# A change to a kernel

A Trainium2 kernel in raw Bass. Each change is traced through the code before it is run; then its result is given, and at the end why.

## The inputs

From the reference program:

~~~python
D_MODEL = 1024
BATCH = 1
SEQ = 256
DEPTH = 1
DEC_BATCH = 8
DEC_SEQ = 16
PAST_LEN = 512
CHUNK = 64
DK_A = 128
DV_A = 128
H_A = (D_MODEL // 2) // DV_A
QK_A = H_A * DK_A
V_A = H_A * DV_A
QKV_A = 2 * QK_A + V_A
CONV_W = 4
N_B = 64
H_B = (D_MODEL // 2) // N_B
D_B = H_B * N_B
W_LORA = 64
A_LORA = 64
G_LORA = 128
SHIFT_W = 3 * D_B + W_LORA + A_LORA + G_LORA
OFF_ALPHA = QKV_A
OFF_BETA = OFF_ALPHA + H_A
OFF_Z = OFF_BETA + H_A
OFF_RWKV = OFF_Z + V_A
OFF_MERGE = OFF_RWKV + SHIFT_W
IN_W = OFF_MERGE + 2 * D_MODEL
N_EXPERTS = 64
TOP_K = 8
N_GROUPS = 8
TOPK_GROUPS = 4
D_EXPERT = 256
D_SHARED = 256
ROUTED_SCALE = 2.5
DN_ALPHA = (2 * DEPTH) ** 0.25
DN_BETA = (8 * DEPTH) ** -0.25
LN_EPS = 1e-5
GN_EPS = 64e-5
RMS_EPS = 1e-6
kernel_name = 'hybrid_gdn_rwkv7_moe_stream_step'
~~~

The reference program's inputs, by name, type and shape:

~~~text
x_prompt: float32 [1, 256, 1024]
x_sample: float32 [8, 16, 1024]
c_prompt: float32 [1, 1024]
c_sample: float32 [8, 1024]
state_gdn_conv: float32 [1, 8, 3, 1536]
state_gdn: float32 [1, 8, 4, 128, 128]
state_rwkv_shift: float32 [1, 8, 1, 1792]
state_rwkv: float32 [1, 8, 8, 64, 64]
w_ada: float32 [1, 1024, 6144]
b_ada: float32 [1, 6144]
w_in: float32 [1, 1024, 5896]
conv_w: float32 [1, 4, 1536]
a_log: float32 [1, 4]
dt_bias: float32 [1, 4]
gdn_norm_w: float32 [1, 128]
mu_shift: float32 [1, 1792]
w0: float32 [1, 512]
w2: float32 [1, 64, 512]
a0: float32 [1, 512]
a2: float32 [1, 64, 512]
g2: float32 [1, 128, 512]
k_k: float32 [1, 512]
k_a: float32 [1, 512]
r_k: float32 [1, 8, 64]
lnx_g: float32 [1, 512]
lnx_b: float32 [1, 512]
p_a: float32 [1, 512, 1024]
p_b: float32 [1, 512, 1024]
w_o: float32 [1, 1024, 1024]
ln1_g: float32 [1, 1024]
ln1_b: float32 [1, 1024]
router_w: float32 [1, 1024, 64]
router_bias: float32 [1, 64]
we_gate: float32 [1, 64, 1024, 256]
we_up: float32 [1, 64, 1024, 256]
we_down: float32 [1, 64, 256, 1024]
ws_gate: float32 [1, 1024, 256]
ws_up: float32 [1, 1024, 256]
ws_down: float32 [1, 256, 1024]
ln2_g: float32 [1, 1024]
ln2_b: float32 [1, 1024]
~~~

## The kernel

This version passes the check below. Parts that the changes do not touch are left out, as marked.

~~~python
import concourse.bass as bass
from concourse import mybir
from contextlib import ExitStack
F32 = mybir.dt.float32
I32 = mybir.dt.int32
ALU = mybir.AluOpType
ACT = mybir.ActivationFunctionType
AX = mybir.AxisListType
P = 128
D = 1024
KC = D // P
SEQ = 256
NSEQ, LS = 8, 16
TILES = 3
T = TILES * P
HA = 4
HB, NB = 8, 64
PAIRS = HB // 2
DB = HB * NB
QKV = 3 * HA * P
QB = QKV // P
SHIFT_W = 3 * DB + 64 + 64 + 128
RB = SHIFT_W // P
OFF_ALPHA = QKV
OFF_Z = QKV + 2 * HA
OFF_RWKV = OFF_Z + HA * P
OFF_MERGE = OFF_RWKV + SHIFT_W
NE, NG, DE = 64, 8, 256
GE = NE // NG
ROUTED_SCALE = 2.5
DN_ALPHA = 2 ** 0.25
LN_EPS, GN_EPS, RMS_EPS, L2_EPS = 1e-5, 64e-5, 1e-6, 1e-6
EXP_NEG_HALF = 0.6065306597126334
QW = 3 + SEQ + NSEQ * (LS + 3)
RW = 1 + SEQ + NSEQ * (LS + 1)
ORDER = [2, 0, 1]
LEVELS = [4, 7, 7]
INV0 = [3 * sum(LEVELS[:q]) for q in range(TILES)]
RING = 3
BIG = 1e30
NOWHERE = 65536
N_ACT = 8
N_SLOT = 5
N_FIX = 5
N_SOLO = 16
SOLO, PAIR = P, 64
KEY_FIX = 25000
R_TOK, R_CHOSEN, R_GATES, R_PERM, R_PICKED, R_IDS, R_ROWS, R_MOST = range(1, 9)
M_SCORE, M_COUNT, M_PERM, M_POS = range(1, 5)
PREP_ZRAW, PREP_XT, PREP_FR, PREP_F, PREP_S, PREP_Z = 1, 2, 4, 6, 6, 14
def expert_tasks():
    pairs = [(r, r + 1) for r in range(N_SOLO, NE, 2)]
    solos = [(r,) for r in range(N_FIX, N_SOLO)]
    out = [(r,) for r in range(N_FIX)]
    for i, pair in enumerate(pairs):
        out.append(pair)
        while solos and (N_SOLO - N_FIX - len(solos) + 1) * len(pairs) <= (i + 1) * (N_SOLO - N_FIX):
            out.append(solos.pop(0))
    return out + solos
TASKS = expert_tasks()
N_TASK = len(TASKS)
ORDER_IN = [r for task in TASKS for r in task]
TASK_OF = [j for j, task in enumerate(TASKS) for r in task]
SLOTS_OF = [[(n + 1) % N_SLOT for n in range(NE) if TASK_OF[n] == j] for j in range(N_TASK)]
N_USE = (NE + 1) // N_SLOT
YIN = [(f"r_wd{j}", 16 * N_USE + 16) for j in range(5)] + [("r_gu0", 32 * N_USE + 16)]
USE_OF = [[(n + 1) // N_SLOT for n in range(NE) if TASK_OF[n] == j] for j in range(N_TASK)]
C_ADA, C_CONV, C_MU, C_W0, C_A0, C_KK, C_KA, C_RK = 0, 48, 96, 110, 114, 118, 122, 126
def hybrid_kernel(nc, x_prompt, x_sample, c_prompt, c_sample, state_gdn_conv, state_gdn,
# ... lines 70 to 75 left out
    with ctx:
        def sb(name, shape):
            return ctx.enter_context(nc.sbuf_tensor(name, shape, F32))
        sems = {}
        def S(name):
            if name not in sems:
                sems[name] = ctx.enter_context(nc.semaphore(name))
            return sems[name]
        class Steps:
            def __init__(self, eng, own):
                self.eng, self.own, self.n = eng, own, {}
            def do(self, ins, name=None, hold=True):
                name = name or self.own
                self.n[name] = self.n.get(name, 0) + 1
                ins.then_inc(S(name), 1)
                if hold:
                    self.eng.wait_ge(S(name), self.n[name])
        def flat(t, n, off=0):
            names = "abcd"[:len(t.shape) - 1]
            ap = t[tuple([slice(None)] * len(t.shape))]
            if len(names) > 1:
                ap = ap.rearrange(f"p {' '.join(names)} -> p ({' '.join(names)})")
            return ap[:, off:off + n]
        ident = sb("ident", [P, P])
# ... lines 100 to 107 left out
        par = sb("par", [P, 130])
# ... lines 109 to 114 left out
        hT = hx[:, 0:KC * T].rearrange("p (k t) -> p k t", k=KC)
# ... lines 116 to 119 left out
        modT = sb("modT", [P, 48, 9])
        qr = sb("qr", [P, QB * QW + RB * RW])
        qkv = qr[:, 0:QB * QW].rearrange("p (b t) -> p b t", b=QB)
        rwp = qr[:, QB * QW:].rearrange("p (b t) -> p b t", b=RB)
# ... lines 124 to 139 left out
        NT = sb("NT", [P, 512])
        aT = sb("aT", [P, 512])
        MT = sb("MT", [P, HB, 512])
        inv = sb("inv", [P, 4, 3, 512])
        xs = sb("xs", [P, TILES, D])
# ... lines 145 to 151 left out
        slot_ids = ctx.enter_context(nc.sbuf_tensor("slot_ids", [P, 6, 2], I32))
        slot_gate = sb("slot_gate", [P, 6])
        most = ctx.enter_context(nc.sbuf_tensor("most", [P, 1], I32))
        tok_id = sb("tok_id", [P, TILES, 2])
        h_rows = nc.dram_tensor("h_rows", [T, D], F32).ap()
        y_rows = nc.dram_tensor("y_rows", [T * N_ACT, D], F32).ap()
        ga_dram = nc.dram_tensor("ga_dram", [9, D], F32).ap()
        c_sb = flat(gate, D)[0:9, :]
        mod_part = flat(MT, RING * 512, 1024)[0:105, :].rearrange("p (u n) -> p u n", u=RING)
# ... lines 161 to 164 left out
        past_r = flat(MT, P)[0:112, :]
        past_q = flat(MT, 3 * P, P).rearrange("p (a c) -> p a c", a=3)[0:96]
# ... lines 167 to 169 left out
        par_a = flat(MT, P, 3584)[0:110, :]
        par_b = flat(MT, P, 3712)[0:20, :]
        Xp, XTp, T1p = [flat(inv, 768, 768 * i).rearrange("p (g x) -> p g x", g=3) for i in range(3)]
        lvl_wide = flat(inv, 768).rearrange("p (l i) -> p l i", l=6)
        XT, YW = [flat(inv, 1536, 3072 + 1536 * i).rearrange("p (g x) -> p g x", g=3) for i in range(2)]
# ... lines 175 to 181 left out
        DT = flat(xs, 512)
# ... lines 183 to 247 left out
        bank = [ctx.enter_context(nc.psum_tensor(f"bank{i}", [P, 512], F32)) for i in range(8)]
        def rw_bank(h):
            return bank[[6, 7, 4, 5][h % 4]]
        MG_STEPS = {(1, "g"): [0], (1, "kq"): [1], (1, "kv"): [7], (1, "av"): [2, 3], (1, "ry"): [6, 7, 2],
                    (2, "g"): [0], (2, "kq"): [1], (2, "kv"): [7], (2, "av"): [2, 3], (2, "ry"): [6, 7, 2]}
        mg_n = 0
        for key, banks in MG_STEPS.items():
            MG_STEPS[key] = [(mg_n + i, bk) for i, bk in enumerate(banks)]
            mg_n += len(banks)
        GA_STEPS = [(kind, j) for kind in range(2) for j in range(2)]
        def level_half(ap, l, odd):
            return ap.rearrange("p (b two x) -> p b two x", two=2, x=1 << l)[:, :, odd, :]
        RT_BANK = [[7, 0, 1], [0, 2, 3]]
        def kind_of(t):
            return int(t == 2)
        UPD_BANK, ZST_BANK = [1, 4, 6, 7], [1, 5, 6, 7]
        ROW32 = [slice(32 * j, 32 * j + 32) for j in range(4)]
        def seqs(ap, n=LS):
            return ap.rearrange("p (s t) -> p s t", s=NSEQ)
        def tok(t):
            return slice(t * P, (t + 1) * P)
        def col(c):
            return par[:, c:c + 1]
        w_in_v = w_in[0].rearrange("(k p) n -> p k n", p=P)
        w_ada_v = w_ada[0].rearrange("(k p) n -> p k n", p=P)
        w_o_v = w_o[0].rearrange("(k p) n -> p k n", p=P)
        RING_IN = [(OFF_RWKV, 512), (OFF_RWKV + 512, 512), (OFF_RWKV + 1024, 512), (OFF_RWKV + 1536, 256),
                   (OFF_Z, 512), (0, 512), (512, 512), (1024, 512)]
        N_ADA = 12
        N_ADA1 = 4
        RING_SEQ = [("ada", i) for i in range(N_ADA1)]
        for i in range(4):
            RING_SEQ += [("in", i), ("ada", N_ADA1 + 2 * i), ("ada", N_ADA1 + 2 * i + 1)]
        RING_SEQ += [("in", i) for i in range(4, 8)]
        def ring_use(n):
            kind, i = RING_SEQ[n]
            return ("ada_mm", i + 1) if kind == "ada" else ("proj_mm", [4, 8, 12, 14, 17, 21, 25, 29][i])
        def ada_bank(n):
            return bank[[3, 4, 6][n % 3] if n < N_ADA1 else n % 3]
        RING_BASE = [len(range(i, N_ADA + len(RING_IN), RING)) for i in range(RING)]
        RING_MG = [RING_BASE[i] + len(range(i, 8, 3)) for i in range(RING)]
        NP_Z, NP_QKV, NP_MG, NP_END = RB, RB + 3, RB + QB + 3, RB + QB + 3 + 16
        S_BANK = [6, 7, 5]
        S_DOWN = [(2, 3), (7, 4), (5, 4)]
        def gu_bank(j):
            return bank[[2, 3, 7][j % 3]]
        def two(ap):
            return ap.rearrange("p (w n) -> p w n", w=2)
        def rows_of(j):
            n = P // len(TASKS[j])
            return [slice(n * i, n * i + n) for i in range(len(TASKS[j]))]
        def left_tasks(eng, task):
            with eng.Fori(0, N_SOLO) as i:
                for u in range(2):
                    task(i, SOLO + P * u, i * 2 + u)
            with eng.Fori(0, NE - N_SOLO) as i:
                for u in range(3):
                    task(i + N_SOLO, PAIR + P * u, i * 3 + 2 * N_SOLO + u)
        block = ctx.enter_context(nc.Block())
        n_const, n_ident, n_route = [0], [0], [0]
        @block.gpsimd
        def _(pool):
            st = Steps(pool, "pool_chain")
            def fill(ap, value):
                st.do(pool.memset(ap, value))
            def where(ap, pattern, base, cm, op=ALU.is_ge, other=0.0):
                st.do(pool.affine_select(out=ap, in_=ap, compare_op=op, fill=other, base=base,
                                         pattern=pattern, channel_multiplier=cm))
            def diagonal(ap, lead, n, width):
                where(ap, lead + [[-width, n], [0, width]], 0, 1)
                where(ap, lead + [[width, n], [0, width]], width - 1, -1)
# ... lines 319 to 414 left out
            def mark():
                pool.sem_inc(S("dma_go"))
            def gather(j):
                pool.wait_ge(S("r_ids"), j + 1)
                if j >= 2:
                    pool.wait_ge(S("r_turn"), j - 1)
                mark()
                pool.indirect_dma_start(xt[:, j % 2, :], None, h_rows,
                                        bass.IndirectOffsetOnAxis(slot_ids[:, j % 6, 0:1], 0),
                                        bounds_check=T - 1, oob_is_err=False).then_inc(S(f"r_xg{j % 2}"), 16)
            def scatter(j):
                pool.wait_ge(S("r_oA"), j + 1)
                pool.wait_ge(S("r_oD"), j + 1)
                mark()
                pool.indirect_dma_start(y_rows, bass.IndirectOffsetOnAxis(slot_ids[:, j % 6, 1:2], 0),
                                        obuf[j % 2], None, bounds_check=N_ACT * T - 1, oob_is_err=False
                                        ).then_inc(S(f"r_sc{j % 2}"), 16)
# ... lines 432 to 461 left out
        def _(sp_):
            def load(dst, src, name):
                sp_.dma_start(dst, src).then_inc(S(name), 16)
            load(c_sb[0:1, :], c_prompt, "c_in")
            load(c_sb[1:9, :], c_sample, "c_in")
            def ring_load(n):
                if n >= RING:
                    name, value = ring_use(n - RING)
                    sp_.wait_ge(S(name), value)
                kind, i = RING_SEQ[n]
                c0, w = (512 * i, 512) if kind == "ada" else RING_IN[i]
                load(ring[:, n % RING, :, 0:w], (w_ada_v if kind == "ada" else w_in_v)[:, :, c0:c0 + w], f"ring{n % RING}")
            for n in range(RING):
                ring_load(n)
            load(xs[:, 0:2, :], x_prompt[0].rearrange("(t p) d -> p t d", p=P), "x_in")
            load(xs[:, 2, :], x_sample.rearrange("s t d -> (s t) d"), "x_in")
            for b in range(RB):
                load(past_r[NSEQ * b:NSEQ * (b + 1), :], state_rwkv_shift[0, :, 0, tok(b)], "past_in")
            for b in range(QB):
                load(past_q[24 * (b % 4):24 * (b % 4 + 1), b // 4, :],
                     state_gdn_conv[0, :, :, tok(b)].rearrange("s w c -> (s w) c"), "past_in")
            for n in range(RING, len(RING_SEQ)):
                ring_load(n)
            sp_.wait_ge(S("proj_mm"), NP_MG)
            load(Ss, state_gdn[0].rearrange("s h k v -> k s h v"), "gdn_in")
            sp_.wait_ge(S("seq_prep"), PREP_ZRAW)
            for h in range(2):
                for s in range(NSEQ):
                    load(Zraw[64 * h:64 * h + 64, s, :, 64 * h:64 * h + 64],
                         state_rwkv[0, s, h:HB:2].rearrange("b v k -> v b k"), "rwkv_in")
            for w in range(4):
# ... lines 493 to 499 left out
                else:
                    for b in range(RB):
                        sp_.dma_start(shift_p[0, 0, :, tok(b)], last_out[9 * b:9 * b + 1, tok(w)]).then_inc(S("out"), 16)
                        sp_.dma_start(shift_s[0, :, 0, tok(b)], last_out[9 * b + 1:9 * b + 9, tok(w)]).then_inc(S("out"), 16)
# ... lines 504 to 507 left out
            def mg_load(i):
                load(mg_w[i % 3], w_in_v[:, :, OFF_MERGE + 256 * i:OFF_MERGE + 256 * (i + 1)], f"ring{i % 3}")
# ... lines 510 to 548 left out
            def in_w(w):
                return w.rearrange("(p k) n -> p k n", p=P)
            def dyn_in(w, e):
                return w[0, bass.ds(e, 1)].rearrange("e (p k) n -> p (e k) n", p=P)
            def dyn_out(w, e):
                return w[0, bass.ds(e, 1)].rearrange("e (p k) n -> p (e k) n", p=P)
# ... lines 555 to 559 left out
            def load_in(n):
                slot, r = (n + 1) % N_SLOT, ORDER_IN[n]
                expert[n] = r if r < N_FIX else sp_.value_load(rank_ids[0:1, r:r + 1], min_val=0, max_val=NE - 1)
                if n >= N_SLOT:
                    sp_.wait_ge(S("r_gu_mm"), TASK_OF[n - N_SLOT] + 1)
                sp_.dma_start(gu_w[slot][:, 0], dyn_in(we_gate, expert[n])).then_inc(S(f"r_gu{slot}"), 16)
                sp_.dma_start(gu_w[slot][:, 1], dyn_in(we_up, expert[n])).then_inc(S(f"r_gu{slot}"), 16)
            def load_out(n):
                slot = (n + 1) % N_SLOT
                if n >= N_SLOT:
                    sp_.wait_ge(S("r_dn_mm"), TASK_OF[n - N_SLOT] + 1)
                sp_.dma_start(wd_w[slot], dyn_out(we_down, expert[n])).then_inc(S(f"r_wd{slot}"), 16)
# ... lines 572 to 574 left out
            for n in range(3):
                load_in(n)
                load_out(n)
            sp_.wait_ge(S("x_turned"), 18)
            sp_.wait_ge(S("sgu_mm"), 3)
            load_in(3)
# ... lines 581 to 597 left out
                def left(r, first, g):
                    e = sp_.value_load(rank_ids[0:1, bass.ds(r, 1)], min_val=0, max_val=NE - 1)
                    sp_.wait_ge(S("l_done"), g + 1)
                    sp_.dma_start(gu_w[3][:, 0], dyn_in(we_gate, e)).then_inc(S("r_gu2"), 16)
                    sp_.dma_start(gu_w[3][:, 1], dyn_in(we_up, e)).then_inc(S("r_gu2"), 16)
                    sp_.dma_start(wd_w[3], dyn_out(we_down, e)).then_inc(S("r_gu2"), 16)
# ... lines 604 to 608 left out
            for t in range(TILES):
                sp_.wait_ge(S("y_ready"), t + 1)
                dst = y_p[0, tok(t), :] if t < 2 else y_s.rearrange("s t d -> (s t) d")
                sp_.dma_start(dst, xs[:, t, :]).then_inc(S("out"), 16)
            sp_.wait_ge(S("gdn_in"), 48)
            sp_.wait_ge(S("out"), n_out + 48)
        @block.scalar
        def _(act):
            st = Steps(act, "act_chain")
            def load(dst, src, name):
                act.dma_start(dst, src).then_inc(S(name), 16)
            def f(out, in_, func, name=None, hold=True, **kw):
                st.do(act.activation(out, in_, func, **kw), name, hold)
            def lengths(n):
                act.wait_ge(S("len_mm"), n)
                f(len_rows, bank[n - 1][0:8, 0:T], ACT.Sqrt, "len_ev", hold=False, bias=L2_EPS)
            def root(ap, k):
                act.wait_ge(S("var_in"), k)
                f(ap, ap, ACT.Sqrt, "var_root", hold=False)
            act.wait_ge(S("c_in"), 32)
            f(c_sb, c_sb, ACT.Silu, "c_silu")
            load(par_a[C_ADA:C_ADA + 48, :], b_ada[0].rearrange("(b c) -> b c", c=P), "par_in")
            load(par_a[C_CONV:C_CONV + 48, :], conv_w[0].rearrange("w (b c) -> (w b) c", c=P), "par_in")
            load(par_a[C_MU:C_MU + RB, :], mu_shift[0].rearrange("(b c) -> b c", c=P), "par_in")
            for i, v in enumerate((w0[0], a0[0], k_k[0], k_a[0], r_k[0].rearrange("h n -> (h n)"))):
                load(par_b[4 * i:4 * i + 4, :], v.rearrange("(b c) -> b c", c=P), "par_in")
            load(a_neg[:, :], a_log[0].partition_broadcast(P), "row_in")
            load(dtb[:, :], dt_bias[0].partition_broadcast(P), "row_in")
            load(gnw[:, :], gdn_norm_w[0].partition_broadcast(P), "row_in")
            load(lnx[:, 0, :], lnx_g[0].partition_broadcast(P), "row_in")
            load(lnx[:, 1, :], lnx_b[0].partition_broadcast(P), "row_in")
            def mod_rows(n):
                act.wait_ge(S("ada_mm"), n + 1)
                if n >= RING:
                    act.wait_ge(S("ada_t"), n - RING + 1)
                for j in range(4):
                    rows = slice(32 * j, 32 * j + 9)
                    f(mod_part[rows, n % RING, :], ada_bank(n)[rows, :], ACT.Copy,
                      "ada_row" if j == 3 else "act_chain", hold=False)
            act.wait_ge(S("pool_chain"), n_ident[0])
            for n in range(N_ADA1):
                mod_rows(n)
            load(w2a2[0:64, :], w2[0], "row_in")
            load(w2a2[64:128, :], a2[0], "row_in")
            load(g2_sb, g2[0], "row_in")
            load(w_ab[:, :, :], w_in_v[:, :, OFF_ALPHA:OFF_Z], "row_in")
            def projected(n):
                act.wait_ge(S("proj_mm"), n + 1)
                b = bank[4 + n % 4]
                row, pad = (rwp[:, n, :], 1) if n < RB else (qkv[:, n - NP_QKV, :], 3)
                f(row[:, pad:pad + SEQ], b[:, 0:SEQ], ACT.Copy, hold=False)
                f(row[:, pad + SEQ:].rearrange("p (s t) -> p s t", s=NSEQ)[:, :, pad:], seqs(b[:, SEQ:T]),
                  ACT.Copy, "proj_ev", hold=False)
            def conv_silu(j):
                act.wait_ge(S("conv_sum"), j + 1)
                f(qkv[:, j, 0:T], conv_acc[:, j % 2, :], ACT.Silu, "conv_silu", hold=False)
            def merge_gates(steps):
                for b, bk in steps:
                    act.wait_ge(S("proj_mm"), NP_MG + b + 1)
                    f(sg[:, b, :], bank[bk][:, 0:T], ACT.Sigmoid, "proj_ev", hold=False)
            def mg(q, key):
                merge_gates(MG_STEPS.get((q, key), []))
            act.wait_ge(S("past_ev"), 2)
            load(par[:, 24:40].rearrange("p (w k) -> p w k", w=2),
                 b_ada[0, 3 * D:5 * D].rearrange("(w p k) -> p w k", w=2, p=P), "par_in")
            for n in range(RB):
                projected(n)
                if n % 4 == 3 or n == RB - 1:
                    mod_rows(N_ADA1 + 2 * (n // 4))
                    mod_rows(N_ADA1 + 2 * (n // 4) + 1)
            act.wait_ge(S("mixed"), RB)
            f(rwp[0:64, 12, 0:T], rwp[0:64, 12, 0:T], ACT.Tanh)
            f(rwp[:, 13, 0:T], rwp[:, 13, 0:T], ACT.Sigmoid, "lora_in")
            for b in range(PAIRS):
                for w, (dst, c) in enumerate(((F1, C_W0), (F3, C_A0))):
                    act.wait_ge(S("lora_mm"), 2 * b + w + 1)
                    f(dst[:, b, :], bank[2 * (b % 2) + w][:, 0:T], ACT.Sigmoid, "lora_ev", hold=False,
                      bias=col(c + b))
            lengths(1)
            for t in range(3):
# ... lines 689 to 786 left out
            for i in range(6):
                act.wait_ge(S("x_turned"), 12 + i + 1)
                f(h2_tok[:, i // 2, 512 * (i % 2):512 * (i % 2) + 512], bank[i][:, :], ACT.Copy, "h2_tok", hold=False)
            act.wait_ge(S("h2_tok"), 6)
            for t in range(3):
                load(h_rows[tok(t), :], h2_tok[:, t, :], "h_out")
            def s_silu(j):
                act.wait_ge(S("sgu_mm"), j + 1)
                f(sil[:, j % 2, :], bank[S_BANK[j]][:, 0:DE], ACT.Silu, "s_silu", hold=False)
            def s_actT(j):
                act.wait_ge(S("s_turn"), j + 1)
                f(actT[:, j % 2, :], bank[S_BANK[j]][:, 0:2 * P], ACT.Copy, "s_actT", hold=False)
            def s_out(j):
                act.wait_ge(S("sdn_mm"), j + 1)
                for i in range(2):
                    f(y_sh[:, j, 512 * i:512 * i + 512], bank[S_DOWN[j][i]][:, :], ACT.Copy, "y_sh", hold=False)
            def turned(j):
                act.wait_ge(S("r_turn"), j + 1)
                act.activation(hgT[:, j % 2, 0:4, :].rearrange("p k c -> p (k c)"), bank[0][:, :], ACT.Copy
                               ).then_inc(S("r_hgA"), 1)
# ... lines 807 to 819 left out
            def out_half(j):
                act.wait_ge(S("r_dn_mm"), j + 1)
                if j >= 2:
                    act.wait_ge(S(f"r_sc{j % 2}"), 16 * (j // 2))
                act.activation(obuf[j % 2][:, 0:512], bank[4][:, :], ACT.Copy).then_inc(S("r_oA"), 1)
# ... lines 825 to 836 left out
                def left(r, first, g):
                    act.wait_ge(S("r_turn"), g + 1 + N_TASK)
                    act.activation(hgT[:, 0, 0:4, :].rearrange("p k c -> p (k c)"), bank[0][:, :], ACT.Copy
                                   ).then_inc(S("r_hgA"), 1)
                    act.wait_ge(S("r_gu_mm"), g + 1 + N_TASK)
                    act.activation(sil[:, 0, :], bank[2][:, 0:DE], ACT.Silu).then_inc(S("r_silu"), 1)
                    act.wait_ge(S("r_ta"), g + 1 + N_TASK)
                    act.activation(actT[:, 0, :], bank[2][:, 0:2 * P], ACT.Copy).then_inc(S("r_actT"), 1)
                    act.wait_ge(S("r_dn_mm"), g + 1 + N_TASK)
                    act.activation(obuf[0][:, 0:512], bank[4][:, :], ACT.Copy).then_inc(S("r_oA"), 1)
# ... lines 847 to 850 left out
        def _(dve):
            st = Steps(dve, "dve_chain")
            V = nc.vector
            def tt(out, a, b, op, name=None, hold=True):
                st.do(V.tensor_tensor(out, a, b, op), name, hold)
            def ts(out, a, s1, s2, op0, op1=None, name=None, hold=True):
                if op1 is None:
                    st.do(V.tensor_scalar(out, a, s1, None, op0), name, hold)
                else:
                    st.do(V.tensor_scalar(out, a, s1, s2, op0, op1), name, hold)
            def stt(out, a, s, b, op0, op1, name=None, hold=True):
                st.do(V.scalar_tensor_tensor(out=out, in0=a, scalar=s, in1=b, op0=op0, op1=op1), name, hold)
            def cp(out, a, name=None, hold=True):
                st.do(V.tensor_copy(out, a), name, hold)
            def rsum(out, a, name=None):
                st.do(V.tensor_reduce(out, a, AX.X, ALU.add), name)
            def over(ap, n):
                return ap.unsqueeze(2).broadcast_to([P, ap.shape[1], n])
            def inv_root(ap, scale, eps, k):
                ts(ap, ap, scale, eps, ALU.mult, ALU.add, "var_in")
                dve.wait_ge(S("var_root"), k)
                st.do(V.reciprocal(ap, ap))
            dve.wait_ge(S("start_t"), 1)
            cp(cT[:, :, :], bank[1][:, 0:72].rearrange("p (k r) -> p k r", r=9), "start_ev")
            dve.wait_ge(S("pool_chain"), n_const[0])
            dve.wait_ge(S("start_t"), 2)
            cp(par[:, :], bank[0][:, 0:130], "start_ev")
            dve.wait_ge(S("start_t"), 3)
            cp(rwp[:, :, 1 + SEQ:].rearrange("p b (s t) -> p b s t", s=NSEQ)[:, :, :, 0],
               bank[2][:, 0:112].rearrange("p (b s) -> p b s", s=NSEQ), "past_ev")
            qs = qkv[:, :, 3 + SEQ:].rearrange("p b (s t) -> p b s t", s=NSEQ)
            for w in range(3):
                cp(qs[:, :, :, w], bank[2][:, 112:400].rearrange("p (b s w) -> p b s w", s=NSEQ, w=3)[:, :, :, w],
                   "past_ev" if w == 2 else None)
            def mod_blocks(src, b0, b1, plus_one):
                tt(modT[:, b0:b1, :], src[:, 9 * b0:9 * b1].rearrange("p (b r) -> p b r", r=9),
                   over(par[:, b0:b1], 9), ALU.add)
                for b in plus_one:
                    ts(modT[:, b:b + 8, :], modT[:, b:b + 8, :], 1.0, None, ALU.add, name="mod_ev")
            dve.wait_ge(S("ada_t"), N_ADA1)
            mod_blocks(bank[5], 0, 16, [8])
            def modulate(before, shift, scale, banks, tiles=range(TILES)):
                for i in range(6):
                    t, k0 = i // 2, 4 * (i % 2)
                    if t not in tiles:
                        continue
                    dve.wait_ge(S("x_turned"), before + i + 1)
                    src = bank[banks[i]][:, :].rearrange("p (k t) -> p k t", k=4)
                    out = hT[:, k0:k0 + 4, tok(t)]
                    sc, sh = modT[:, scale + k0:scale + k0 + 4, :], modT[:, shift + k0:shift + k0 + 4, :]
                    if t < 2:
                        sc, sh = over(sc[:, :, 0], P), over(sh[:, :, 0], P)
                    else:
                        src, out = [v.rearrange("p k (s t) -> p k s t", s=NSEQ) for v in (src, out)]
                        sc, sh = [v[:, :, 1:9].unsqueeze(3).broadcast_to([P, 4, NSEQ, LS]) for v in (sc, sh)]
                    tt(out, src, sc, ALU.mult)
                    tt(out, out, sh, ALU.add, "hT")
            modulate(0, 0, 8, [0, 2, 3, 4, 6, 7])
            for b in range(RB):
                dve.wait_ge(S("proj_ev"), b + 1)
                row = rwp[:, b, :]
                srow = row[:, 1 + SEQ:].rearrange("p (s t) -> p s t", s=NSEQ)
                cp(last_r[:, b, 0:1], row[:, SEQ:SEQ + 1])
                cp(last_r[:, b, 1:9], srow[:, :, LS])
                tt(shift_tmp[:, 0:SEQ], row[:, 0:SEQ], row[:, 1:1 + SEQ], ALU.subtract)
                tt(seqs(shift_tmp[:, SEQ:T]), srow[:, :, 0:LS], srow[:, :, 1:], ALU.subtract)
                ts(shift_tmp, shift_tmp, col(C_MU + b), None, ALU.mult)
                tt(shift_tmp[:, 0:SEQ], shift_tmp[:, 0:SEQ], row[:, 1:1 + SEQ], ALU.add)
                tt(seqs(shift_tmp[:, SEQ:T]), seqs(shift_tmp[:, SEQ:T]), srow[:, :, 1:], ALU.add)
                cp(row[:, 0:T], shift_tmp, "mixed")
            dve.wait_ge(S("ada_t"), N_ADA)
            dve.wait_ge(S("par_in"), 16 * 9)
            mod_blocks(bank[3], 16, 48, [16, 32, 40])
            dve.wait_ge(S("ab_mm"), 1)
            cp(ab[:, :, :], bank[7][:, 0:24].rearrange("p (t c) -> p t c", t=3))
            dve.wait_ge(S("row_in"), 16 * 9)
            tt(sp_tmp[:, 0], ab[:, :, 0:HA], dtb[:, :].unsqueeze(1).broadcast_to([P, 3, HA]), ALU.add)
            ts(sp_tmp[:, 1], sp_tmp[:, 0], -1.0, None, ALU.mult)
            tt(sp_tmp[:, 1], sp_tmp[:, 0], sp_tmp[:, 1], ALU.min, "ab_ev")
# ... lines 930 to 998 left out
            def add_update(r):
                dve.wait_ge(S("seq_prep"), PREP_S + 2 * r + 2)
                dve.wait_ge(S("seq_upd"), r + 1)
                for j in range(4):
                    sl = Ss[:, 2 * j:2 * j + 2, 2 * r:2 * r + 2, :]
                    tt(sl, sl, bank[UPD_BANK[j]][:, :].rearrange("p (h s v) -> p s h v", h=2, s=2), ALU.add,
                       "seq_ev", hold=False)
# ... lines 1006 to 1166 left out
            def over_t(ap, n):
                return ap.unsqueeze(2).broadcast_to([P, TILES, n])
            dve.wait_ge(S("route_mm"), M_SCORE)
            dve.wait_ge(S("pool_chain"), n_route[0])
            cp(count_up, bank[7][:, P:2 * P])
            for t in range(TILES):
# ... lines 1173 to 1209 left out
            def s_act(j):
                dve.wait_ge(S("s_silu"), j + 1)
                tt(act_t[:, j % 2, :], sil[:, j % 2, :], bank[S_BANK[j]][:, DE:2 * DE], ALU.mult, "s_act")
# ... lines 1213 to 1225 left out
            def spread(j):
                hot, r = onehot[:, j % 2], TASKS[j][0]
                if len(TASKS[j]) == 1:
                    V.tensor_tensor(hot, count_up.unsqueeze(1).broadcast_to([P, TILES, P]),
                                    over_t(pos[:, :, r], P), ALU.is_equal).then_inc(S("r_hot"), 1)
                else:
                    V.tensor_tensor(hot.rearrange("p t (w c) -> p t w c", w=2),
                                    count_up[:, 0:PAIR].unsqueeze(1).unsqueeze(1).broadcast_to([P, TILES, 2, PAIR]),
                                    pos[:, :, r:r + 2].unsqueeze(3).broadcast_to([P, TILES, 2, PAIR]),
                                    ALU.is_equal).then_inc(S("r_hot"), 1)
            def ids(j):
                dve.wait_ge(S("r_ids_mm"), j + 1)
                n, s = len(TASKS[j]), j % 6
                for i, rows in enumerate(rows_of(j)):
                    V.tensor_copy(slot_gate[rows, s:s + 1], bank[6][rows, 3 * i + 2:3 * i + 3])
                    last = V.tensor_scalar(slot_ids[rows, s, :], bank[6][rows, 3 * i:3 * i + 2], float(NOWHERE),
                                           None, ALU.add)
                last.then_inc(S("r_ids"), 1)
            def turned(j):
                dve.wait_ge(S("r_turn"), j + 1)
                V.tensor_copy(hgT[:, j % 2, 4:8, :].rearrange("p k c -> p (k c)"), bank[1][:, :]
                              ).then_inc(S("r_hgD"), 1)
            def out_half(j):
                dve.wait_ge(S("r_dn_mm"), j + 1)
                if j >= 2:
                    dve.wait_ge(S(f"r_sc{j % 2}"), 16 * (j // 2))
                V.tensor_copy(obuf[j % 2][:, 512:1024], bank[5][:, :]).then_inc(S("r_oD"), 1)
# ... lines 1253 to 1309 left out
        def _(pe):
            st = Steps(pe, "pe_chain")
            mm, tr = nc.tensor.matmul, nc.tensor.transpose
            def sig(ins, name):
                st.do(ins, name, hold=False)
            pe.wait_ge(S("pool_chain"), n_ident[0])
            pe.wait_ge(S("c_silu"), 1)
            for k in range(KC):
                last = tr(bank[1][:, 9 * k:9 * k + 9], c_sb[:, tok(k)], ident[0:9, 0:9])
            sig(last, "start_t")
            def turn_x(banks, name, tiles=range(TILES), by_row=False):
                for i in range(6):
                    t, k0 = i // 2, 4 * (i % 2)
                    if t not in tiles:
                        continue
                    for k in range(k0, k0 + 4):
                        cols = slice(k, D, KC) if by_row else tok(k)
                        last = tr(bank[banks[i]][:, tok(k - k0)], xs[:, t, cols], ident[:, :])
                    sig(last, name)
            pe.wait_ge(S("start_ev"), 1)
            ring_n = [0] * RING
            def ring_wait(n):
                u = n % RING
                ring_n[u] += 1
                pe.wait_ge(S(f"ring{u}"), 16 * ring_n[u])
                return u
            def modulation(n, n_ring):
                u = ring_wait(n_ring)
                for k in range(KC):
                    last = mm(ada_bank(n)[32 * (k % 4):32 * (k % 4) + 9, :], cT[:, k, :], ring[:, u, k, :],
                              start=(k < 4), stop=(k >= 4))
                sig(last, "ada_mm")
            def turn_modulation(n):
                pe.wait_ge(S("ada_row"), n + 1)
                if 6 <= n < 10:
                    half = slice(64 * (n % 2), 64 * (n % 2) + 64)
                    for k in range(KC):
                        c = 9 * (24 + 8 * ((n - 6) // 2) + k)
                        last = mm(bank[3][half, c:c + 9], mod_part[:, n % RING, k:512:KC], part_sel,
                                  start=True, stop=True)
                for c in range(0 if 6 <= n < 10 else 4):
                    last = mm(bank[5 if n < N_ADA1 else 3][:, 36 * n + 9 * c:36 * n + 9 * c + 9],
                              mod_part[:, n % RING, tok(c)], part_sel, start=True, stop=True)
                sig(last, "ada_t")
            for n in range(N_ADA1):
                modulation(n, n)
                if n:
                    turn_modulation(n - 1)
            turn_modulation(N_ADA1 - 1)
            pe.wait_ge(S("pool_chain"), n_const[0])
            pe.wait_ge(S("par_in"), 16 * 8)
            tr(bank[0][:, 0:110], par_a, ident[0:110, 0:110])
            sig(tr(bank[0][:, 110:130], par_b, ident[0:20, 0:20]), "start_t")
            pe.wait_ge(S("past_in"), 16 * (RB + QB))
            tr(bank[2][:, 0:112], past_r, ident[0:112, 0:112])
            for a in range(3):
                last = tr(bank[2][:, 112 + 96 * a:112 + 96 * (a + 1)], past_q[:, a, :], ident[0:96, 0:96])
            sig(last, "start_t")
            pe.wait_ge(S("x_in"), 32)
            pe.wait_ge(S("start_ev"), 2)
            pe.wait_ge(S("past_ev"), 2)
            turn_x([0, 2, 3, 4, 6, 7], "x_turned")
            pe.wait_ge(S("hT"), 6)
            def project(n, u, c):
                if n >= 4:
                    pe.wait_ge(S("proj_ev"), n - 3)
                for k in range(KC):
                    last = mm(bank[4 + n % 4][:, 0:T], ring[:, u, k, tok(c)], hT[:, k, :],
                              start=(k == 0), stop=(k == KC - 1))
                sig(last, "proj_mm")
            def project_ring(j, blocks):
                n_ring = RING_SEQ.index(("in", j))
                u = n_ring % RING
                if blocks[0] == 0:
                    ring_wait(n_ring)
                first = sum(w // P for _, w in RING_IN[:4]) + 3 + 4 * (j - 5) if j > 4 else 4 * j
                for c in blocks:
                    project(first + c, u, c)
            for j in range(4):
                project_ring(j, range(RING_IN[j][1] // P))
                n = N_ADA1 + 2 * j
                modulation(n, RING_SEQ.index(("ada", n)))
                modulation(n + 1, RING_SEQ.index(("ada", n + 1)))
                turn_modulation(n)
                turn_modulation(n + 1)
            pe.wait_ge(S("row_in"), 16 * 9)
            pe.wait_ge(S("proj_ev"), RB)
            for t in range(3):
                for k in range(KC):
                    last = mm(bank[7][:, 8 * t:8 * t + 8], hT[:, k, tok(t)], w_ab[:, k, :],
                              start=(k == 0), stop=(k == KC - 1))
            sig(last, "ab_mm")
            pe.wait_ge(S("lora_in"), 1)
            for b in range(PAIRS):
                for w in range(2):
                    if (b, w) == (1, 1):
                        pe.wait_ge(S("mod_ev"), 4)
                    if b >= 2:
                        pe.wait_ge(S("lora_ev"), 2 * (b - 2) + w + 1)
# ... lines 1409 to 1457 left out
            pe.wait_ge(S("len_used"), PAIRS + 8)
            pe.wait_ge(S("last_q"), QB)
            for w in range(4):
                if w < 3:
# ... lines 1462 to 1478 left out
            def merge_gates(steps):
                for b, bk in steps:
                    i = b // 2
                    if b % 2 == 0:
                        pe.wait_ge(S(f"ring{i % 3}"), 16 * (RING_BASE[i % 3] + i // 3 + 1))
                    for k in range(KC):
                        last = mm(bank[bk][:, 0:T], mg_w[i % 3][:, k, tok(b % 2)], hT[:, k, :],
                                  start=(k == 0), stop=(k == KC - 1))
                    sig(last, "proj_mm")
                    mg_done[0] = NP_MG + b + 1
            def mg(q, key):
                merge_gates(MG_STEPS.get((q, key), []))
            def mg_left():
                if mg_done[0]:
                    pe.wait_ge(S("proj_ev"), mg_done[0])
# ... lines 1494 to 1534 left out
                def n_of(g, h):
                    return NT[:, tok(h)] if g == 0 else MT[:, 4 * (g - 1) + h, 0:P]
                def c64(h, n=64):
                    return slice(n * h, n * h + n)
# ... lines 1539 to 1618 left out
                def update_states(r):
                    for h in (2 * r, 2 * r + 1):
                        for j, rows in enumerate(ROW32):
                            last = mm(bank[UPD_BANK[j]][:, 256 * (h % 2):256 * (h % 2) + 256], Kd[rows, tok(h)],
                                      vnm[rows, :, tok(h)], start=True, stop=True)
                    sig(last, "seq_upd")
# ... lines 1625 to 1635 left out
                def head_cols(h):
                    return slice(NB * h, NB * h + NB)
# ... lines 1638 to 1683 left out
                    def z_out(j, a, b, half):
                        return bank[ZST_BANK[j]][half, 256 * a + 64 * b:256 * a + 64 * b + 64]
# ... lines 1686 to 1722 left out
            def by_p(w, c, bk):
                for k in range(4):
                    last = mm(bank[bk][:, 0:T], pab[w][:, k, tok(c)], yT[:, w, k, :], start=(k == 0), stop=(k == 3))
                sig(last, "pb_mm" if w else "pa_mm")
# ... lines 1727 to 1737 left out
            def spread(i):
                kind, j = GA_STEPS[i]
                sig(mm(bank[i][:, :], req_rows[:, kind, :], ga_rows[:, 512 * j:512 * j + 512],
                       start=True, stop=True), "gat_mm")
# ... lines 1742 to 1757 left out
            turn_x([2, 3, 4, 5, 6, 7], "x_turned", [2], True)
            pe.wait_ge(S("hT"), 12)
            for t in range(3):
                for k in range(KC):
# ... lines 1762 to 1770 left out
            def s_gate_up(j, ks=range(KC)):
                for k in ks:
                    last = mm(two(bank[S_BANK[j]][:, :]), hT[:, k, tok(j)], gu_w[0][:, :, k, :],
                              start=(k == 0), stop=(k == KC - 1))
                if KC - 1 in ks:
                    sig(last, "sgu_mm")
            def s_turn(j):
                pe.wait_ge(S("s_act"), j + 1)
                for k in range(2):
                    last = tr(bank[S_BANK[j]][:, tok(k)], act_t[:, j % 2, k:DE:2], ident[:, :])
                sig(last, "s_turn")
            def s_down(j):
                pe.wait_ge(S("s_actT"), j + 1)
                for i in range(2):
                    for k in range(2):
                        last = mm(bank[S_DOWN[j][i]][:, :], actT[:, j % 2, tok(k)],
                                  wd_w[0][:, k, 512 * i:512 * i + 512], start=(k == 0), stop=(k == 1))
                sig(last, "sdn_mm")
            def turn_in(j):
                pe.wait_ge(S(f"r_xg{j % 2}"), 16 * (j // 2 + 1))
                if j >= 1:
                    pe.wait_ge(S("r_hgA"), j)
                    pe.wait_ge(S("r_hgD"), j)
                for k in range(KC):
                    last = tr(bank[k // 4][:, tok(k % 4)], xt[:, j % 2, tok(k)], ident[:, :])
                last.then_inc(S("r_turn"), 1)
            def find(j):
                r, n = TASKS[j][0], len(TASKS[j])
                pe.wait_ge(S("r_hot"), j + 1)
                if j >= 1:
                    pe.wait_ge(S("r_ids"), j)
                for t in range(TILES):
                    last = mm(bank[6][:, 0:3 * n], onehot[:, j % 2, t, :],
                              slot_rows[:, t, r:r + n, :].rearrange("p e c -> p (e c)"),
                              start=(t == 0), stop=(t == TILES - 1))
                last.then_inc(S("r_ids_mm"), 1)
# ... lines 1807 to 1809 left out
            pe.wait_ge(S("h2_tok"), 6)
            pe.wait_ge(S("pool_chain"), n_route[0])
            pe.wait_ge(S("route"), R_CHOSEN)
            for t in range(TILES):
# ... lines 1814 to 1935 left out
_INS = ['x_prompt', 'x_sample', 'c_prompt', 'c_sample', 'state_gdn_conv', 'state_gdn', 'state_rwkv_shift',
# ... lines 1937 to 1939 left out
_OUTS = [(1, SEQ, D), (NSEQ, LS, D), (1, 1, 3, QKV), (1, 1, HA, P, P), (1, 1, 1, SHIFT_W), (1, 1, HB, NB, NB),
         (1, NSEQ, 3, QKV), (1, NSEQ, HA, P, P), (1, NSEQ, 1, SHIFT_W), (1, NSEQ, HB, NB, NB)]
def kernel(**inputs):
# ... lines 1943 to 1947 left out
    for name in _INS:
        a = _np.ascontiguousarray(inputs[name])
        arrays[f"in_{name}_dram"] = a
        args.append(nc.dram_tensor(f"in_{name}_dram", a.shape, mybir.dt.from_np(a.dtype), kind="ExternalInput").ap())
    for i, shape in enumerate(_OUTS):
        args.append(nc.dram_tensor(f"out_{i}_dram", shape, F32, kind="ExternalOutput").ap())
# ... lines 1954 to 1957 left out
~~~

## The check

Each version is built for the chip and then run in the instruction-level simulator with its race detector on. The run must end, and the outputs must be finite and agree with the reference within bounds. A version can fail by a data race, a semaphore race, a deadlock, NaN or inf, wrong values, a read of memory that it has not written, or a refusal by the build. The simulator fills memory that was never written with NaN and refuses most reads of bytes that still belong to an earlier tile. The race detector takes semaphore waits and drains, with what follows from them, as order. Queue order serves between TensorE's matmuls and transposes, except in the row-tile case below; on another engine it does not order a compute instruction's write after an earlier compute instruction's read, whatever the distance. It also counts as data races, when nothing orders them, two engines on one PSUM bank and 32-partition quadrant, reads included; two matmuls from different row tiles of one tiling mode into one bank and quadrant; and two Pool instructions in which different Q7 cores both read or both write the same 16 partitions, the cores being counted from each operand's start partition. A wait on an engine's compute instruction covers its earlier compute instructions. Most reads of SBUF or PSUM bytes last written under another tensor's name are refused, padding included.

## Change 1, to the kernel above

~~~diff
--- before.py
+++ after.py
@@ -254,6 +254,8 @@
         for key, banks in MG_STEPS.items():
             MG_STEPS[key] = [(mg_n + i, bk) for i, bk in enumerate(banks)]
             mg_n += len(banks)
+        X_FIRST = [(0, 0), (0, 2), (2, 0), (2, 4), (0, 4), (0, 6)]
+        X_BANK = [0, 2, 7, 3, 4, 6]
         GA_STEPS = [(kind, j) for kind in range(2) for j in range(2)]
         def level_half(ap, l, odd):
             return ap.rearrange("p (b two x) -> p b two x", two=2, x=1 << l)[:, :, odd, :]
@@ -283,7 +285,7 @@
             kind, i = RING_SEQ[n]
             return ("ada_mm", i + 1) if kind == "ada" else ("proj_mm", [4, 8, 12, 14, 17, 21, 25, 29][i])
         def ada_bank(n):
-            return bank[[3, 4, 6][n % 3] if n < N_ADA1 else n % 3]
+            return bank[[3, 4, 6, 1][n] if n < N_ADA1 else n % 3]
         RING_BASE = [len(range(i, N_ADA + len(RING_IN), RING)) for i in range(RING)]
         RING_MG = [RING_BASE[i] + len(range(i, 8, 3)) for i in range(RING)]
         NP_Z, NP_QKV, NP_MG, NP_END = RB, RB + 3, RB + QB + 3, RB + QB + 3 + 16
@@ -475,12 +477,14 @@
                 ring_load(n)
             load(xs[:, 0:2, :], x_prompt[0].rearrange("(t p) d -> p t d", p=P), "x_in")
             load(xs[:, 2, :], x_sample.rearrange("s t d -> (s t) d"), "x_in")
+            for n in range(RING, 2 * RING):
+                ring_load(n)
             for b in range(RB):
                 load(past_r[NSEQ * b:NSEQ * (b + 1), :], state_rwkv_shift[0, :, 0, tok(b)], "past_in")
             for b in range(QB):
                 load(past_q[24 * (b % 4):24 * (b % 4 + 1), b // 4, :],
                      state_gdn_conv[0, :, :, tok(b)].rearrange("s w c -> (s w) c"), "past_in")
-            for n in range(RING, len(RING_SEQ)):
+            for n in range(2 * RING, len(RING_SEQ)):
                 ring_load(n)
             sp_.wait_ge(S("proj_mm"), NP_MG)
             load(Ss, state_gdn[0].rearrange("s h k v -> k s h v"), "gdn_in")
@@ -641,13 +645,19 @@
                 act.wait_ge(S("ada_mm"), n + 1)
                 if n >= RING:
                     act.wait_ge(S("ada_t"), n - RING + 1)
-                for j in range(4):
+                n_rows = 2 if n < N_ADA1 else 4
+                for j in range(n_rows):
                     rows = slice(32 * j, 32 * j + 9)
                     f(mod_part[rows, n % RING, :], ada_bank(n)[rows, :], ACT.Copy,
-                      "ada_row" if j == 3 else "act_chain", hold=False)
+                      "ada_row" if j == n_rows - 1 else "act_chain", hold=False)
             act.wait_ge(S("pool_chain"), n_ident[0])
             for n in range(N_ADA1):
                 mod_rows(n)
+            act.wait_ge(S("mod_ev"), 1)
+            for k in range(4):
+                act.wait_ge(S("x_turned"), k // 2 + 1)
+                f(hT[:, k, 0:SEQ], bank[X_BANK[k // 2]][:, SEQ * (k % 2):SEQ * (k % 2) + SEQ], ACT.Identity, "hT_act",
+                  hold=False, scale=modT[:, 8 + k, 0:1], bias=modT[:, k, 0:1])
             load(w2a2[0:64, :], w2[0], "row_in")
             load(w2a2[64:128, :], a2[0], "row_in")
             load(g2_sb, g2[0], "row_in")
@@ -668,7 +678,7 @@
                     f(sg[:, b, :], bank[bk][:, 0:T], ACT.Sigmoid, "proj_ev", hold=False)
             def mg(q, key):
                 merge_gates(MG_STEPS.get((q, key), []))
-            act.wait_ge(S("past_ev"), 2)
+            act.wait_ge(S("start_ev"), 5)
             load(par[:, 24:40].rearrange("p (w k) -> p w k", w=2),
                  b_ada[0, 3 * D:5 * D].rearrange("(w p k) -> p w k", w=2, p=P), "par_in")
             for n in range(RB):
@@ -872,16 +882,19 @@
                 st.do(V.reciprocal(ap, ap))
             dve.wait_ge(S("start_t"), 1)
             cp(cT[:, :, :], bank[1][:, 0:72].rearrange("p (k r) -> p k r", r=9), "start_ev")
-            dve.wait_ge(S("pool_chain"), n_const[0])
+            def mod_rows(n):
+                dve.wait_ge(S("ada_mm"), n + 1)
+                if n >= RING:
+                    dve.wait_ge(S("ada_t"), n - RING + 1)
+                for j in (2, 3):
+                    rows = slice(32 * j, 32 * j + 9)
+                    cp(mod_part[rows, n % RING, :], ada_bank(n)[rows, :], "start_ev" if j == 3 else None, hold=False)
+            dve.wait_ge(S("pool_chain"), n_ident[0])
+            for n in range(3):
+                mod_rows(n)
             dve.wait_ge(S("start_t"), 2)
-            cp(par[:, :], bank[0][:, 0:130], "start_ev")
-            dve.wait_ge(S("start_t"), 3)
-            cp(rwp[:, :, 1 + SEQ:].rearrange("p b (s t) -> p b s t", s=NSEQ)[:, :, :, 0],
-               bank[2][:, 0:112].rearrange("p (b s) -> p b s", s=NSEQ), "past_ev")
-            qs = qkv[:, :, 3 + SEQ:].rearrange("p b (s t) -> p b s t", s=NSEQ)
-            for w in range(3):
-                cp(qs[:, :, :, w], bank[2][:, 112:400].rearrange("p (b s w) -> p b s w", s=NSEQ, w=3)[:, :, :, w],
-                   "past_ev" if w == 2 else None)
+            cp(par[:, :], bank[5][:, 144:274], "start_ev")
+            mod_rows(3)
             def mod_blocks(src, b0, b1, plus_one):
                 tt(modT[:, b0:b1, :], src[:, 9 * b0:9 * b1].rearrange("p (b r) -> p b r", r=9),
                    over(par[:, b0:b1], 9), ALU.add)
@@ -905,7 +918,26 @@
                         sc, sh = [v[:, :, 1:9].unsqueeze(3).broadcast_to([P, 4, NSEQ, LS]) for v in (sc, sh)]
                     tt(out, src, sc, ALU.mult)
                     tt(out, out, sh, ALU.add, "hT")
-            modulate(0, 0, 8, [0, 2, 3, 4, 6, 7])
+            for i in (2, 3):
+                k0 = X_FIRST[i][1]
+                dve.wait_ge(S("x_turned"), i + 1)
+                src, out = [v.rearrange("p k (s t) -> p k s t", s=NSEQ) for v in (
+                    bank[X_BANK[i]][:, :].rearrange("p (k t) -> p k t", k=4), hT[:, k0:k0 + 4, tok(2)])]
+                sc, sh = [modT[:, b + k0:b + k0 + 4, 1:9].unsqueeze(3).broadcast_to([P, 4, NSEQ, LS]) for b in (8, 0)]
+                tt(out, src, sc, ALU.mult)
+                tt(out, out, sh, ALU.add, "hT")
+            for k in range(4, KC):
+                dve.wait_ge(S("x_turned"), k // 2 + 3)
+                ts(hT[:, k, 0:SEQ], bank[X_BANK[k // 2 + 2]][:, SEQ * (k % 2):SEQ * (k % 2) + SEQ], modT[:, 8 + k, 0:1],
+                   modT[:, k, 0:1], ALU.mult, ALU.add, "hT", hold=False)
+            dve.wait_ge(S("pool_chain"), n_const[0])
+            dve.wait_ge(S("start_t"), 3)
+            cp(rwp[:, :, 1 + SEQ:].rearrange("p b (s t) -> p b s t", s=NSEQ)[:, :, :, 0],
+               bank[1][:, 72:184].rearrange("p (b s) -> p b s", s=NSEQ), "past_ev")
+            qs = qkv[:, :, 3 + SEQ:].rearrange("p b (s t) -> p b s t", s=NSEQ)
+            for w in range(3):
+                cp(qs[:, :, :, w], bank[1][:, 184:472].rearrange("p (b s w) -> p b s w", s=NSEQ, w=3)[:, :, :, w],
+                   "past_ev" if w == 2 else None)
             for b in range(RB):
                 dve.wait_ge(S("proj_ev"), b + 1)
                 row = rwp[:, b, :]
@@ -1341,6 +1373,8 @@
                 sig(last, "ada_mm")
             def turn_modulation(n):
                 pe.wait_ge(S("ada_row"), n + 1)
+                if n < N_ADA1:
+                    pe.wait_ge(S("start_ev"), [2, 3, 4, 6][n])
                 if 6 <= n < 10:
                     half = slice(64 * (n % 2), 64 * (n % 2) + 64)
                     for k in range(KC):
@@ -1351,29 +1385,43 @@
                     last = mm(bank[5 if n < N_ADA1 else 3][:, 36 * n + 9 * c:36 * n + 9 * c + 9],
                               mod_part[:, n % RING, tok(c)], part_sel, start=True, stop=True)
                 sig(last, "ada_t")
-            for n in range(N_ADA1):
-                modulation(n, n)
-                if n:
-                    turn_modulation(n - 1)
-            turn_modulation(N_ADA1 - 1)
-            pe.wait_ge(S("pool_chain"), n_const[0])
+            def turn_first(i):
+                t0, k0 = X_FIRST[i]
+                for j in range(4):
+                    t, k = (j % 2, k0 + j // 2) if t0 == 0 else (2, k0 + j)
+                    last = tr(bank[X_BANK[i]][:, tok(j)], xs[:, t, tok(k)], ident[:, :])
+                sig(last, "x_turned")
+            modulation(0, 0)
+            modulation(1, 1)
+            turn_modulation(0)
+            modulation(2, 2)
+            turn_modulation(1)
             pe.wait_ge(S("par_in"), 16 * 8)
-            tr(bank[0][:, 0:110], par_a, ident[0:110, 0:110])
-            sig(tr(bank[0][:, 110:130], par_b, ident[0:20, 0:20]), "start_t")
-            pe.wait_ge(S("past_in"), 16 * (RB + QB))
-            tr(bank[2][:, 0:112], past_r, ident[0:112, 0:112])
-            for a in range(3):
-                last = tr(bank[2][:, 112 + 96 * a:112 + 96 * (a + 1)], past_q[:, a, :], ident[0:96, 0:96])
-            sig(last, "start_t")
+            tr(bank[5][:, 144:254], par_a, ident[0:110, 0:110])
+            sig(tr(bank[5][:, 254:274], par_b, ident[0:20, 0:20]), "start_t")
             pe.wait_ge(S("x_in"), 32)
-            pe.wait_ge(S("start_ev"), 2)
-            pe.wait_ge(S("past_ev"), 2)
-            turn_x([0, 2, 3, 4, 6, 7], "x_turned")
-            pe.wait_ge(S("hT"), 6)
+            for i in range(3):
+                turn_first(i)
+            turn_modulation(2)
+            for i in range(3, 6):
+                turn_first(i)
+            modulation(3, 3)
+            turn_modulation(3)
+            def turn_past():
+                pe.wait_ge(S("past_in"), 16 * (RB + QB))
+                tr(bank[1][:, 72:184], past_r, ident[0:112, 0:112])
+                for a in range(3):
+                    last = tr(bank[1][:, 184 + 96 * a:184 + 96 * (a + 1)], past_q[:, a, :], ident[0:96, 0:96])
+                sig(last, "start_t")
             def project(n, u, c):
                 if n >= 4:
                     pe.wait_ge(S("proj_ev"), n - 3)
                 for k in range(KC):
+                    if n == 0 and k < 4:
+                        pe.wait_ge(S("hT_act"), k + 1)
+                        pe.wait_ge(S("hT"), 1)
+                    if n == 0 and k >= 4:
+                        pe.wait_ge(S("hT"), k - 1)
                     last = mm(bank[4 + n % 4][:, 0:T], ring[:, u, k, tok(c)], hT[:, k, :],
                               start=(k == 0), stop=(k == KC - 1))
                 sig(last, "proj_mm")
@@ -1386,7 +1434,13 @@
                 for c in blocks:
                     project(first + c, u, c)
             for j in range(4):
-                project_ring(j, range(RING_IN[j][1] // P))
+                if j == 0:
+                    project_ring(0, range(2))
+                    turn_past()
+                    project_ring(0, range(2, 4))
+                    pe.wait_ge(S("past_ev"), 2)
+                else:
+                    project_ring(j, range(RING_IN[j][1] // P))
                 n = N_ADA1 + 2 * j
                 modulation(n, RING_SEQ.index(("ada", n)))
                 modulation(n + 1, RING_SEQ.index(("ada", n + 1)))
~~~

### Trace

1. Hunks in the diff's order.
- New tables `X_FIRST` and `X_BANK = [0, 2, 7, 3, 4, 6]`.
- `ada_bank` for n<4 becomes banks 3, 4, 6, 1.
- SP: ring loads 3 to 5 move before the `past_in` loads.
- ACT: `mod_rows` copies two quadrants for n<4. It then writes `hT[:, 0..3, 0:256]` from banks 0 and 2, signalling `hT_act`. The `par` reload waits `start_ev` 5.
- DVE: new `mod_rows` for quadrants 2 and 3, `par` read from bank 5 columns 144:274, new `hT` writes, and past copies moved later onto bank 1.
- PE: `turn_modulation` waits `start_ev` [2,3,4,6]; new `turn_first`; par transposes into bank 5; `turn_past` into bank 1; per-k waits in `project(0)`; wait on `past_ev` 2 after ring block 0.

2. `start_ev` counts. The cT copy gives 1; `mod_rows(0..2)` give 2, 3, 4; `cp(par...)` gives 5; `mod_rows(3)` gives 6. PE waits 2, 3, 4, 6 for n = 0..3. Only DVE increments it, so each value names one instruction. ACT waits 5 before the DMA into `par[:, 24:40]`, so that DMA follows the copy of all 130 columns; `mod_blocks(bank[5], 0, 16, [8])` reads only columns 0:16. The counts agree.

3. Does the split of mod rows put ACT and DVE on one bank and quadrant? ACT reads partitions 0:9 and 32:41, DVE 64:73 and 96:105. The quadrants differ, and the Trainium skill's page on PSUM lets different quadrants of one bank be accessed together. For n=3, slot 0 of `mod_part` is rewritten after `ada_t` 1 on both engines. Both wait `ada_mm` n+1 before reading. DVE also waits `n_ident` of the pool chain, as ACT does. Clean.

4. Reuse by `turn_first`. Bank 3 (i=3) was read by both `mod_rows(0)`; `turn_modulation(0)` waited `ada_row` 1 and `start_ev` 2. Bank 4 (i=4) is covered by `ada_row` 2 and `start_ev` 3. Bank 6 (i=5) is covered by `turn_modulation(2)`, which waits `ada_row` 3 and `start_ev` 4 and stands before i=3. Modulation 3 writes bank 1, whose cT read ended at `start_ev` 1. These writes are ordered.

5. Bank 5. `turn_modulation(n)` writes columns 36n to 36n+36, so 0:144 in all; the par transposes take 144:274. The columns are disjoint and every group is single-shot, so `has_written` clearing harms nothing. Does anything separate the DVE read from a PE write, though? DVE runs `mod_rows(2)` (`start_ev` 4), waits `start_t` 2, then reads bank 5 in `cp(par[:, :], bank[5][:, 144:274], "start_ev")` (`start_ev` 5). After signalling `start_t` 2, PE waits `x_in` 32, runs `turn_first(0..2)`, then `turn_modulation(2)`, which waits `ada_row` 3 and `start_ev` 4 only. It then writes `bank[5][:, 72:108]` on 128 partitions. Value 4 precedes the par copy and does not cover it. `turn_first(0..2)` waits on nothing, and `ada_row` 3 comes from ACT, which by then has waited only on PE and the pool. The copy does not wait on `ada_t` either. The read and the write touch all four quadrants of bank 5 unordered: a bank conflict under the check, though columns differ. Only `turn_modulation(3)`, with value 6, falls after it.

6. `hT` counters. `hT_act` reaches 1..4 for k=0..3. DVE gives `hT` 1 for tile 2, k 0..3, 2 for tile 2, k 4..7, then 3, 4, 5, 6 for k=4..7 over tokens 0:256. PE waits `hT_act` k+1 and `hT` 1 for k<4, and `hT` k-1 = 3..6 for k≥4. As operands these are all covered. The modT inputs of ACT are covered by `mod_ev` 1: the held add of columns 0:16 precedes it.

7. `x_turned` values: ACT k=0,1 waits 1 (bank 0) and k=2,3 waits 2 (bank 2). DVE i=2 waits 3 (bank 7) and i=3 waits 4 (bank 3). k=4,5 waits 5 (bank 4) and k=6,7 waits 6 (bank 6). `turn_first` lays out column blocks j as t=j%2, k=k0+j//2, so `SEQ * (k % 2)` selects one k with both tiles. The mapping is right. ACT scale and bias are [P,1] operands, legal per the skill's page on ScalarE; DVE takes one PSUM tensor input per instruction.

8. Output bank of `project(0)`. `bank[4 + n % 4]` with n=0 is bank 4, columns 0:384. Bank 4 also holds the transposed x for k=4,5 in columns 0:512. Who reads it last? DVE, `ts(hT[:, k, 0:SEQ], bank[X_BANK[k // 2 + 2]]...` for k=4 (columns 0:256) and k=5 (256:512), signalling `hT` 3 and 4. The first write of `project(0)` is the k=0 matmul with `start=True`, after `hT_act` 1 and `hT` 1. Value 1 is given when DVE has finished only tile 2, k 0..3. Could an earlier PE wait help? `modulation(3, 3)` and `turn_modulation(3)` wait `ring0`, `ada_row` 4 and `start_ev` 6, all before any `hT` write. `project_ring(0, range(2))` adds only `ring_wait(4)`, a weight load gated by `ada_mm`. `proj_ev` is not waited for n<4. Nothing makes the k=0 matmul follow the k=4 and k=5 reads.

9. By likely timing, after `hT` 1 DVE still has two held tensor ops on bank 3 before it reaches bank 4, while PE needs only `hT_act` 1. The matmul can land first: bank 4 columns 0:384 then hold partial products, and `hT` k=4 and half of k=5 come out wrong. It is the same bytes, write against read, unordered.

10. Remaining bank reuse. `project(1)` uses bank 5: its reader `mod_blocks` precedes `mod_ev` 1, hence `hT_act` 1. `project(2)` uses bank 6 after `hT` 6; `project(3)` uses bank 7, covered likewise. `turn_past` writes bank 1 after `ada_row` 4 and `start_ev` 6; modulation 4 returns to bank 1 after `past_ev` 2. Modulation 5 uses bank 2, whose ACT reads end at `hT_act` 4. These close.

11. Deadlock. `ring_load(3..5)` waits `ada_mm` 1..3, reached without `past_in`. Past loads follow, `turn_past` waits them after `project(1)`, and DVE waits `start_t` 3 after all `hT` writes. PE waits `past_ev` 2 with nothing owed by PE in between. ACT's `mod_ev` wait rests on `ada_t` 4, reached without the later ACT loads. No cycle. ACT's evictions into `rwp` now start without the former `n_const` order; the pool fills are in left-out lines, so this stays undecided.

12. Weighing. Two unordered pairs stand in the printed lines: bank 5, the par copy against `turn_modulation(2)`, and bank 4, the k=4,5 reads against the first matmul of `project(0)`. The first is met earlier; the second also threatens values. The race detector should report either before values are compared. The forecast is a data race.

Verdict before the run: it fails with a data race (chance of passing: 4 in 100).

### Result

The version failed with a data race.

~~~text
PsumBankConflict: PSUM bank conflict (core 0): DVE READ(bank5) and the earlier PE WRITE(bank5) both use PSUM bank 5, partitions 0-31, and nothing orders them: the earlier instruction is PE instruction #58 and engine DVE is only synchronized with PE instructions through #42.
Prior Instruction I-5756 :  PE Matmult out=[dt.float32@bank5_set+99:[[512, 128], [1, 9]]] in=[dt.float32@MT_set+928:[[4096, 105], [1, 9]], dt.float32@MT_set+2432:[[4096, 105], [1, 128]]] start_tensor_calc=True stop_tensor_calc=True tile_size=(128, 128) tile_position=(0, 0)  update:S[ada_t]++1
Current Instruction I-3284 : DVE TensorCopy wait:S[start_t]>=2 out=[dt.float32@par_set:[[130, 128], [1, 130]]] in=[dt.float32@bank5_set+144:[[512, 128], [1, 130]]]  update:S[start_ev]++1
~~~

## Trying a fix

Step 5 found it: the current DVE TensorCopy is the `par` copy, `bank5_set+144`; the prior PE matmul at `bank5_set+99`, 72+27, is the last of `turn_modulation(2)`. DVE's clock stops at PE #42, before #58. Step 8's bank 4 overlap is mended too, through `X_BANK`.

~~~diff
--- before.py
+++ after.py
@@ -256,5 +256,5 @@
             mg_n += len(banks)
         X_FIRST = [(0, 0), (0, 2), (2, 0), (2, 4), (0, 4), (0, 6)]
-        X_BANK = [0, 2, 7, 3, 4, 6]
+        X_BANK = [0, 2, 4, 3, 7, 6]
         GA_STEPS = [(kind, j) for kind in range(2) for j in range(2)]
         def level_half(ap, l, odd):
@@ -1375,5 +1375,5 @@
                 pe.wait_ge(S("ada_row"), n + 1)
                 if n < N_ADA1:
-                    pe.wait_ge(S("start_ev"), [2, 3, 4, 6][n])
+                    pe.wait_ge(S("start_ev"), [2, 3, 5, 6][n])
                 if 6 <= n < 10:
                     half = slice(64 * (n % 2), 64 * (n % 2) + 64)
~~~

Value 5 puts the `par` copy before `turn_modulation(2)`; `start_t` 2 precedes that wait, so no cycle forms. Bank 4 now holds tile 2's first half, whose reads end at `hT` 1, which `project(0)` awaits; `turn_modulation(1)` has freed it before `turn_first(2)`. Bank 7 is next written after `hT` 6. The main risk is left-out Pool fills against the earlier ACT evictions into `rwp`. Passing is likelier than not. Chance of passing: 80 in 100.

The patched version passed the check.

The run confirms both hunks together under the check; the patched version was not run on a chip. The patch cures: `start_ev` 5 is the lowest count that covers the copy, so `turn_modulation(2)` can no longer overlap it. Swapping banks 4 and 7 leaves the waits of `project(0)` as they are, but no run tested that hunk alone. The forecast's risk over Pool fills was a guess at left-out lines, and none was reported.

## Why change 1 failed

The deciding rule is the check's: two engines on one bank and quadrant need an order, reads included. The skill's PSUM page agrees: TensorE writing against VectorE reading one bank and quadrant raises `PSUM_COLLISION`, even at disjoint columns, and the reader mostly gets wrong data. A chip meets this whenever the two accesses overlap in time (not run); `par` may then hold wrong values. Before the change the par transposes had bank 0, and PE waited `start_ev` 2 before `turn_x` rewrote it.

The trace in hindsight. Step 5 decided it. One aside there is false: "has waited only on PE and the pool". ACT also waits `act.wait_ge(S("c_in"), 32)`, a DMA count; the conclusion stands, since none of its waits up to `ada_row` 3 is on DVE.

Step 9's "two held tensor ops on bank 3" is also false: one reads bank 3, the `ALU.add` works on `hT`.

The second fault, bank 4 in step 8, is not named by the message and was not run alone. Before the change `pe.wait_ge(S("hT"), 6)` stood ahead of every projection. The patched version needs no such wait for bank 4, since the half tile now there is the one whose reads end by `hT` 1.

Step 11's doubt over the pool fills rests on left-out lines; the patched version leaves the first four evictions without the former `n_const` order and passes in the simulator. The later ones still follow it, since PE waits `past_ev` 2 after ring block 0 and DVE waits `n_const` before those copies.

To carry over. When a change packs a second result into a PSUM bank that TensorE is still filling, check that each TensorE write to a quadrant of it which another engine reads is ordered with that read: the read waits for the write, or the write waits for a count given after the read. Disjoint columns do not help, and a count signalled just before that read does not cover it.
